# A change to a kernel

A Trainium2 kernel in Tile. Each change is traced through the code before it is run; then its result is given, and at the end why.

## The inputs

From the reference program:

~~~python
D_MODEL = 1024
BATCH = 1
SEQ = 2048
DEPTH = 2
GRID_W = 64
CTX_LEN = 256
N_MIXERS = 3
NORM_EPS = 1e-6
A_WIDTH = 2 * D_MODEL
A_CHUNK = 128
A_GROUPS = 8
B_WIDTH = 2 * D_MODEL
B_WINDOWS = (2, 4, 8, 16)
B_GROUP_W = B_WIDTH // len(B_WINDOWS)
C_HEAD_DIM = 64
C_Q_HEADS = D_MODEL // C_HEAD_DIM
C_KV_HEADS = C_Q_HEADS // 4
C_GROUP = C_Q_HEADS // C_KV_HEADS
C_QW = C_Q_HEADS * C_HEAD_DIM
C_KVW = C_KV_HEADS * C_HEAD_DIM
C_WINDOW = 128
C_BLOCK = 128
ROPE_THETA = 10000.0
kernel_name = 'hybrid_gmlp_pool_swa_prefix_dit'
_first_inputs = setup_inputs
_narrow_inputs = setup_inputs
~~~

The reference program's inputs, by name, type and shape:

~~~text
x: float32 [1, 2048, 1024]
c: float32 [1, 1024]
ctx: float32 [1, 256, 1024]
c_ctx: float32 [1024]
ada_w: float32 [2, 1024, 3072]
ada_b: float32 [2, 3072]
norm_g: float32 [2, 1024]
final_g: float32 [1024]
gmlp_w_in: float32 [1, 1024, 6144]
gmlp_vnorm_g: float32 [1, 2048]
gmlp_vnorm_b: float32 [1, 2048]
gmlp_w_s: float32 [1, 8, 128, 128]
gmlp_b_s: float32 [1, 8, 128]
gmlp_w_out: float32 [1, 2048, 1024]
pool_w_in: float32 [1, 1024, 4096]
pool_w_grp: float32 [1, 4, 512, 512]
pool_scale: float32 [1, 2048]
pool_w_out: float32 [1, 2048, 1024]
attn_w_in: float32 [0, 1024, 2560]
attn_sink: float32 [0, 16]
attn_w_out: float32 [0, 1024, 1024]
~~~

## The kernel

This version passes the check below.

~~~python
from collections import deque
from contextlib import ExitStack
from functools import partial
import numpy as np
import concourse.bass as bass
import concourse.tile as tile
from concourse import mybir
from concourse.masks import make_identity
from concourse._compat import with_exitstack
F32 = mybir.dt.float32
F32R = mybir.dt.float32r
AF = mybir.ActivationFunctionType
ALU = mybir.AluOpType
P = 128
D = 1024
L = 2048
KD = D // P
NC = 16
TB = 512
W2 = 2 * TB
WIN = (2, 4, 8, 16)
EPS = 1e-6
SMALL = (("c", KD), ("ada_b0", 24), ("ada_b1", 24), ("norm_g0", KD), ("norm_g1", KD),
         ("vn_g", NC), ("vn_b", NC), ("pool_scale", NC), ("final_g", KD))
NPAIR = 10
LAST = ((W2 - 8, 388), (W2 + 380, 388), (W2 + 768, 256))
class Stream:
    LEAD = 4
    def __init__(self):
        self.jobs, self.ready, self.loaded, self.made, self.ahead = [], {}, 0, 0, 3
    def add(self, *jobs):
        self.jobs.extend(jobs)
        return list(range(len(self.jobs) - len(jobs), len(self.jobs)))
    def make(self, n=1):
        for _ in range(n):
            while self.loaded < min(len(self.jobs), self.made + 1 + self.LEAD):
                load = self.jobs[self.loaded][0]
                if load is not None:
                    load()
                self.loaded += 1
            if self.made < len(self.jobs):
                self.ready[self.made] = self.jobs[self.made][1]()
                self.made += 1
    def get(self, i):
        self.make(max(0, i + self.ahead + 1 - self.made))
        return self.ready[i]
@with_exitstack
def hybrid_kernel(ctx: ExitStack, tc: tile.TileContext, a: dict):
    nc = tc.nc
    cst = ctx.enter_context(tc.tile_pool(name="cst", bufs=1))
    big = ctx.enter_context(tc.tile_pool(name="big", bufs=1))
    pair_pool = ctx.enter_context(tc.tile_pool(name="pair", bufs=NPAIR))
    raw_pool = ctx.enter_context(tc.tile_pool(name="raw", bufs=4))
    sp = ctx.enter_context(tc.tile_pool(name="sp", bufs=2))
    ps = ctx.enter_context(tc.tile_pool(name="ps", bufs=8, space=bass.MemoryType.PSUM))
    dram = ctx.enter_context(tc.tile_pool(name="dram", bufs=1, space=bass.MemoryType.DRAM))
    wf_d = dram.tile([8, 2, P, 2, 4, P], F32, name="wf_d")
    t_d = dram.tile([2, 8, 2, P, W2], F32, name="t_d")
    x1_d = dram.tile([KD, P, L], F32, name="x1_d")
    x2_d = dram.tile([KD, P, W2], F32, name="x2_d")
    s_d = dram.tile([NC, P, L], F32, name="s_d")
    y_d = dram.tile([NC, P, L], F32, name="y_d")
    mx_d = dram.tile([NC, P, L], F32, name="mx_d")
    gs_d = dram.tile([NC, P, L], F32, name="gs_d")
    hs_d = dram.tile([4, 4, P, TB], F32, name="hs_d")
    bt_d = dram.tile([P, L], F32, name="bt_d")
    BIG = {"A": 6, "V": 4, "Q": 2, "X": 2}
    def bigtile(tag, dtype=F32R, name="big"):
        return big.tile([P, W2 * 2], dtype, name=name, tag=tag, bufs=BIG[tag])
    wk = None
    WK = {}
    def work(tag, width=512):
        return wk.tile([P, WK[tag][0]], F32, name=tag, tag=tag, bufs=WK[tag][1])[:, 0:width]
    def bank(name="ps"):
        return ps.tile([P, 512], F32, name=name, tag="ps")
    def part(pair, *idx):
        return tuple(t[idx] for t in pair)
    every = slice(None)
    def mm3(out, w, x, first, last):
        nc.tensor.matmul(out, w[0], x[0], start=first, stop=False)
        nc.tensor.matmul(out, w[0], x[1], start=False, stop=False)
        nc.tensor.matmul(out, w[1], x[0], start=False, stop=last)
    def put(pair, src):
        nc.scalar.copy(pair[0], src)
        nc.vector.tensor_sub(pair[1], src, pair[0].bitcast(F32))
    side = deque()
    def do_side(n=1000):
        for _ in range(min(n, len(side))):
            side.popleft()()
    st = Stream()
    def st_load(dst, src):
        st.last = nc.sync.dma_start(dst, src).ins
    def load(dst, src):
        with tc.issue_after(st.last):
            nc.sync.dma_start(dst, src)
    def new_pair():
        return (pair_pool.tile([P, 512], F32R, name="whi", tag="whi"),
                pair_pool.tile([P, 512], F32R, name="wlo", tag="wlo"))
    def raw_tile():
        return raw_pool.tile([P, W2], F32, name="raw", tag="raw")
    def split(src):
        p = new_pair()
        put(p, src)
        return p
    def half_jobs(src, step=W2):
        box = []
        def load():
            box.append(raw_tile())
            for o in range(0, W2, step):
                st_load(box[0][:, o:o + step], src()[:, o:o + step])
        return (load, lambda: split(box[0][:, 0:512])), (None, lambda: split(box[0][:, 512:W2]))
    def halves(src, step=W2):
        return st.add(*half_jobs(src, step))
    ORDER = (1, 2, 4, 6, 7, 5, 3)
    def unit_jobs(q):
        m = {}
        def load():
            r1, r2 = r = [raw_tile(), raw_tile()]
            for kh in range(2):
                st_load(r[kh], q(kh))
            m["b"] = r1[:, 0:512], r1[:, 512:W2], r2[:, 0:512], r2[:, 512:W2]
        def j1():
            return split(m["b"][0])
        def j2():
            return split(m["b"][2])
        def j4():
            b11, b12, b21, b22 = m["b"]
            nc.vector.tensor_sub(b11, b12, b11)
            m["t2"] = work("t2")
            nc.vector.tensor_sub(m["t2"], b22, b11)
            nc.vector.tensor_sub(b21, b21, m["t2"])
            return split(b21)
        def j7():
            b11, b12, b21, b22 = m["b"]
            nc.vector.tensor_sub(b12, b22, b12)
            return split(b12)
        return [(load, j1), (None, j2), (None, j4), (None, lambda: split(m["t2"])), (None, j7),
                (None, lambda: split(m["b"][0])), (None, lambda: split(m["b"][3]))]
    def unit_jobs_made(m, c, q):
        src = ((q, 0, 0), (q, 1, 0), (t_d, 1, 0), (t_d, 1, 1), (t_d, 0, 1), (t_d, 0, 0), (q, 1, 1))
        jobs, box = [], []
        for i, (t, kh, nh) in enumerate(src):
            o = (i % 2) * 512
            def load(i=i, o=o, t=t, kh=kh, nh=nh):
                if i % 2 == 0:
                    box.append(raw_tile())
                src = t_d[m, c, kh] if t is t_d else q(kh)
                st_load(box[-1][:, o:o + 512], src[:, nh * 512:nh * 512 + 512])
            jobs.append((load, lambda i=i, o=o: split(box[i // 2][:, o:o + 512])))
        return jobs
    def two_units(u, g, mixed):
        n = 3 if mixed else len(ORDER)
        i = st.add(*u[:n], *g[:n], *u[n:], *g[n:])
        m = len(ORDER) + n
        return dict(zip(ORDER, i[:n] + i[2 * n:m])), dict(zip(ORDER, i[n:2 * n] + i[m:]))
    def wf(c, kh):
        return wf_d[c, kh].rearrange("p h k n -> p (h k n)")
    def half_job(src):
        box = []
        def load():
            box.append(raw_tile()[:, 0:512])
            st_load(box[0], src())
        return st.add((load, lambda: split(box[0])))[0]
    def fusion_jobs(g):
        rhs, lhs = [], [[], []]
        for kh in range(2):
            for cc in range(4):
                if kh == 0 and cc % 2 == 0:
                    rhs += halves(lambda cc=cc: a["pool_grp"][g, cc // 2], 512 if g == 0 and cc == 0 else W2)
                lhs[kh].append(half_job(lambda kh=kh, cc=cc: a["pool_wpT"][g, cc, :, kh * 512:kh * 512 + 512]))
        return rhs, lhs
    def v_jobs():
        return [[j for i in range(4) for j in halves(lambda n=n, i=i: a["g_wv"][n, i])] for n in range(4)]
    def ug_jobs():
        return [two_units(unit_jobs(lambda kh, c=c: a["g_wu"][c, kh]), unit_jobs(lambda kh, c=c: a["g_wg"][c, kh]), c == 0)
                for c in range(8)]
    def y0_job(c, b):
        box = []
        def load():
            box.append(work("s"))
            st_load(box[0], y_d[c, :, b * TB:(b + 1) * TB])
        return load, lambda: split(box[0])
    def c_jobs(y, w):
        jobs = []
        for c in range(0, NC, 2):
            h = [half_jobs(lambda c=c: w[c]) for c in (c, c + 1)]
            i = st.add(y(c), h[0][0], y(c + 1), h[1][0], h[0][1], h[1][1])
            jobs.append(((i[0], i[2]), (i[1], i[3]), (i[4], i[5])))
        return jobs
    def c0_jobs(b):
        return c_jobs(lambda c: y0_job(c, b), a["g_wo"])
    def y1_job(c, t0, n, pair):
        box = []
        def load():
            for src in (mx_d, gs_d):
                box.append(work("g", n))
                st_load(box[-1], src[c, :, t0:t0 + n])
        def make():
            mx, gs = box
            nc.vector.scalar_tensor_tensor(mx, mx, psc[:, c:c + 1], gs, ALU.mult, ALU.mult)
            p = pair()
            put(p, mx)
            return p
        return load, make
    def c1_jobs(t0, n):
        return c_jobs(lambda c: y1_job(c, t0, n, lambda: part(new_pair(), every, slice(0, n))), a["p_wo"])
    def c2_jobs(t0, n):
        held = []
        def y(c):
            def pair():
                if c % 4 == 0:
                    tag = ("V", "V", "Q", "X")[c // 4]
                    held.append((bigtile(tag), bigtile(tag)))
                return part(held[c // 4], every, slice((c % 4) * 512, (c % 4) * 512 + n))
            return st.add(y1_job(c, t0, n, pair))
        def w(c, h):
            return [half_job(lambda: a["p_wo"][c][:, h * 512:h * 512 + 512])]
        ys, ws = [], [[], []]
        for c in range(NC):
            ys += y(c)
            ws[0] += w(c, 0)
        for c in range(NC):
            ws[1] += w(c, 1)
        return ys, ws
    jf = [fusion_jobs(g) for g in range(4)]
    jv = [v_jobs() for _ in range(2)]
    jug = [ug_jobs()]
    jc0 = [c0_jobs(0)]
    jv += [v_jobs() for _ in range(2)]
    jc0.append(c0_jobs(1))
    jug.append(ug_jobs())
    jc0 += [c0_jobs(2), c0_jobs(3)]
    def pg_jobs():
        return [two_units(unit_jobs_made(0, c, partial(wf, c)),
                          unit_jobs_made(1, c, lambda kh, c=c: a["p_wg"][c, kh]), False) for c in range(8)]
    FIRST = ((0, 508), (508, 508))
    jpg = [pg_jobs()]
    jc1 = [c1_jobs(*s) for s in FIRST]
    jpg.append(pg_jobs())
    jc2 = [c2_jobs(*s) for s in LAST]
    l0_stack = ExitStack()
    wk = l0_stack.enter_context(tc.tile_pool(name="wk0", bufs=1))
    WK.update(g=(512, 9), s=(512, 4), th=(512, 2), t2=(512, 2), ra=(512, 1), x=(512, 3))
    st.ahead = 4
    st.get(0)
    smalls = cst.tile([P, sum(w for _, w in SMALL)], F32, name="smalls")
    nc.gpsimd.dma_start(smalls, a["smalls"])
    small, o = {}, 0
    for name, w in SMALL:
        small[name] = smalls[:, o:o + w]
        o += w
    c_sb, vg, vb, psc, fg = (small[n] for n in ("c", "vn_g", "vn_b", "pool_scale", "final_g"))
    ada_b = [small[f"ada_b{i}"] for i in range(2)]
    norm_g = [small[f"norm_g{i}"] for i in range(2)]
    ident = cst.tile([P, P], F32, name="ident")
    make_identity(nc, ident)
    ones = cst.tile([P, P], F32, name="ones")
    nc.gpsimd.memset(ones, 1.0)
    nhalf = cst.tile([P, 4], F32, name="nhalf")
    nc.gpsimd.memset(nhalf, -0.5)
    for t in (vg, vb, psc):
        nc.gpsimd.tensor_scalar_mul(t, t, 0.5)
    warm = bank("warm")
    for i in range(10):
        nc.tensor.matmul(warm[:, 0:P], ones, ones, start=True, stop=True)
    th8 = cst.tile([P, KD], F32, name="th8")
    nc.scalar.activation(th8, c_sb, AF.Tanh, scale=0.5)
    cond = cst.tile([P, KD], F32, name="cond")
    nc.vector.scalar_tensor_tensor(cond, th8, 1.0, c_sb, ALU.add, ALU.mult)
    nc.vector.tensor_scalar_mul(cond, cond, 0.5)
    mod = [cst.tile([P, 24], F32, name=f"mod{i}") for i in range(2)]
    acol = [cst.tile([P, KD], F32, name=f"acol{i}") for i in range(2)]
    def ahead(n, fetch, places=2):
        got = []
        def get(i):
            while len(got) < min(n, i + 1 + places):
                got.append(fetch(len(got)))
            return got[i]
        return get
    def ada_steps(i, g0, ng, raw, acc_tile):
        box = []
        cols = slice(g0 * P, (g0 + ng) * P)
        def fetch(k):
            r = raw()[:, 0:ng * P]
            load(r, a["ada_w"][i, k, :, cols])
            return r
        row = ahead(KD, fetch)
        def step(k):
            if k == 0:
                box.append(acc_tile())
            acc = box[0][:, 0:ng * P]
            r = row(k)
            if k == 0:
                nc.vector.tensor_scalar_mul(acc, r, cond[:, 0:1])
            else:
                nc.vector.scalar_tensor_tensor(acc, r, cond[:, k:k + 1], acc, ALU.mult, ALU.add)
        def last():
            acc = box[0]
            pm = bank("pm")
            for m in range(ng):
                nc.tensor.matmul(pm[:, m:m + 1], acc[:, m * P:(m + 1) * P], ones[:, 0:1], start=True, stop=True)
            s = slice(g0, g0 + ng)
            nc.vector.tensor_add(mod[i][:, s], pm[:, 0:ng], ada_b[i][:, s])
            if g0 < 16 <= g0 + ng:
                nc.vector.scalar_tensor_tensor(acol[i], mod[i][:, KD:2 * KD], 1.0, norm_g[i], ALU.add, ALU.mult)
        return [partial(row, 0)] + [partial(step, k) for k in range(KD)] + [last]
    def ada_late(i, *gs):
        return [f for g in gs for f in ada_steps(i, g, 4, lambda: work("x"), lambda: work("ra"))]
    def rsqrt(out, v, tmp):
        pw, cols = v.shape
        power = nc.gpsimd.tensor_tensor(out, v, nhalf[:pw, 0:cols], ALU.pow).ins
        nc.vector.tensor_mul(tmp, out, out)
        nc.vector.tensor_mul(tmp, tmp, v)
        nc.vector.tensor_scalar(tmp, tmp, -0.5, 1.5, ALU.mult, ALU.add)
        nc.vector.tensor_mul(out, out, tmp)
        return power
    class Rms:
        def __init__(self, n, acc, sq):
            self.n, self.acc_tag, self.sq_tag = n, acc, sq
        def square(self, x, first):
            n = self.n
            if first:
                self.acc = work(self.acc_tag, n)
                nc.scalar.activation(self.acc, x, AF.Square)
            else:
                sq = work(self.sq_tag, n)
                nc.scalar.activation(sq, x, AF.Square)
                nc.vector.tensor_add(self.acc, self.acc, sq)
        def root(self):
            n = self.n
            nt = (n + P - 1) // P
            pc = bank("pss")
            for t in range(nt):
                w = min(P, n - t * P)
                nc.tensor.matmul(pc[:w, t:t + 1], self.acc[:, t * P:t * P + w], ones[:, 0:1], start=True, stop=True)
            msq = sp.tile([P, 4], F32, name="msq")
            self.r = sp.tile([P, 4], F32, name="r0")
            tmp = sp.tile([P, 4], F32, name="r1")
            for lo_t, hi_t, w in ((0, n // P, P), (n // P, nt, n % P)):
                if hi_t > lo_t:
                    s = slice(lo_t, hi_t)
                    nc.vector.tensor_scalar(msq[:w, s], pc[:w, s], 1.0 / D, EPS, ALU.mult, ALU.add)
                    self.pow = rsqrt(self.r[:w, s], msq[:w, s], tmp[:w, s])
        def diagonals(self):
            n = self.n
            self.dg = []
            for o in range(0, n, P):
                w = min(P, n - o)
                dg = self.acc[:w, o:o + w]
                nc.vector.tensor_scalar_mul(dg, ident[:w, :w], self.r[:w, o // P:o // P + 1])
                self.dg.append(dg)
        def spread(self, keep=False):
            n = self.n
            pr = bank("pr")
            for t, dg in enumerate(self.dg):
                w = min(P, n - t * P)
                nc.tensor.matmul(pr[:, t * P:t * P + w], ones[:w, :], dg, start=True, stop=True)
            if keep:
                self.out = pr[:, 0:n]
                return
            self.out = sp.tile([P, 512], F32, name="rrow", tag="rrow", bufs=2)[:, 0:n]
            nc.scalar.copy(self.out, pr[:, 0:n])
        def steps(self, row):
            def step(d):
                self.square(row(d), d == 0)
            return [partial(step, d) for d in range(KD)] + [self.root, self.diagonals, self.spread]
    def src0(b):
        return lambda d: a["xT"][d, :, b * TB:(b + 1) * TB]
    def src1(b):
        return lambda d: x1_d[d, :, b * TB:(b + 1) * TB]
    def fetched_rms(src, n, acc, sq, wait=0):
        rms = Rms(n, acc, sq)
        def fetch(d):
            x = work(sq, n)
            load(x, src(d))
            return x
        row = ahead(KD, fetch)
        def step(d):
            x = row(d)
            if d == 0:
                rms.square(x, True)
            else:
                nc.scalar.activation(x, x, AF.Square)
                nc.vector.tensor_add(rms.acc, rms.acc, x)
        pause = [lambda: None] * wait
        return rms, ([partial(row, 0)] + [partial(step, d) for d in range(KD)] + pause
                     + [rms.root] + pause + [rms.diagonals] + pause + [rms.spread])
    QN = {"A11": ("A", 0), "A12": ("A", 0), "A22": ("A", 0), "A21": ("Q", 0),
          "S1": ("V", 0), "S3": ("V", 0), "S2": ("Q", 0), "S4": ("X", 0)}
    class Rows:
        def __init__(self, i, src, rms):
            self.i, self.src, self.rms, self.q = i, src, rms, {}
        def quarter(self, name, k):
            if name not in self.q:
                tag = QN[name][0]
                self.q[name] = (bigtile(tag, name=name), bigtile(tag, name=name))
            return part(self.q[name], every, slice(k * 512, k * 512 + 512))
        def fetch(self, half, d, tile_of):
            x = tile_of()
            load(x, self.src[half](d))
            return x
        def modulate(self, half, d, x):
            i = self.i
            nc.vector.tensor_mul(x, x, self.rms[half].out)
            nc.scalar.activation(x, x, AF.Identity, bias=mod[i][:, d:d + 1], scale=acol[i][:, d:d + 1])
        def half_steps(self, half, rows=None):
            row = rows.__getitem__ if rows is not None else ahead(KD, lambda d: self.fetch(half, d, lambda: work("g")))
            def step(d):
                x = row(d)
                self.modulate(half, d, x)
                put(self.quarter(f"A{half + 1}{d // 4 + 1}", d % 4), x)
            return [partial(row, 0)] + [partial(step, d) for d in range(KD)]
        def sum_steps(self, tile_of, quarters=()):
            xs = {}
            def fetch(k):
                if quarters:
                    xs[k] = [self.fetch(h, kh * 4 + k, tile_of) for h in range(2) for kh in range(2)]
            def mods(k):
                if not quarters:
                    xs[k] = []
                    for name in ("A11", "A12", "A21", "A22"):
                        hi, lo = self.quarter(name, k)
                        xs[k].append(tile_of())
                        nc.vector.tensor_add(xs[k][-1], hi.bitcast(F32), lo.bitcast(F32))
                    return
                if k < 3:
                    fetch(k + 1)
                for j, x in enumerate(xs[k]):
                    self.modulate(j // 2, (j % 2) * 4 + k, x)
            def one(k):
                h11, h12, h21, h22 = xs[k]
                for name, x in (("A11", h11), ("A12", h12), ("A22", h22)):
                    if name in quarters:
                        put(self.quarter(name, k), x)
                s = h22
                nc.vector.tensor_add(s, h21, h22)
                put(self.quarter("S1", k), s)
            def two(k):
                h11, h12, h21, s = xs[k]
                nc.vector.tensor_sub(s, s, h11)
                put(self.quarter("S2", k), s)
                nc.vector.tensor_sub(h21, h11, h21)
                put(self.quarter("S3", k), h21)
            def three(k):
                h11, h12, h21, s = xs[k]
                nc.vector.tensor_sub(h12, h12, s)
                put(self.quarter("S4", k), h12)
            return [partial(fetch, 0)] + [partial(f, k) for k in range(4) for f in (mods, one, two, three)]
        def early_sums(self):
            def make(k):
                x = []
                for name in ("A11", "A12", "A21", "A22"):
                    hi, lo = self.quarter(name, k)
                    x.append(work("g"))
                    nc.vector.tensor_add(x[-1], hi.bitcast(F32), lo.bitcast(F32))
                h11, h12, h21, h22 = x
                nc.vector.tensor_add(h22, h21, h22)
                nc.vector.tensor_sub(h21, h11, h21)
                nc.vector.tensor_sub(h11, h22, h11)
                nc.vector.tensor_sub(h12, h12, h11)
                for j, t in enumerate((h11, h21, h22, h12)):
                    nc.gpsimd.dma_start(hs_d[j, k], t)
            names = [(name, j, k) for j, name in enumerate(("S2", "S3", "S1", "S4")) for k in range(4)]
            def fetch(i):
                x = work("x")
                load(x, hs_d[names[i][1], names[i][2]])
                return x
            row = ahead(len(names), fetch)
            def take(i):
                x = row(i)
                put(self.quarter(names[i][0], names[i][2]), x)
            return [partial(make, k) for k in range(4)], [partial(row, 0)] + [partial(take, i) for i in range(len(names))]
        def operand(self, name):
            return [self.quarter(name, k) for k in range(4)]
    NAME = {1: "A11", 6: "S2", 2: "A12", 7: "S3", 4: "A22", 5: "S1", 3: "S4"}
    def unit(rows, idx, dest, done):
        o11, o12, o21, o22 = dest
        held = []
        def step(pn, pace=1):
            w = st.get(idx[pn])
            x = rows.operand(NAME[pn])
            b = bank("pu")
            for k in range(4):
                mm3(b, part(w, every, slice(k * P, (k + 1) * P)), x[k], k == 0, k == 3)
            if pn == 1:
                nc.scalar.copy(o12, b)
            elif pn == 2:
                nc.vector.tensor_add(o11, o12, b)
                done(0)
            elif pn == 4:
                held.append(b)
            elif pn == 6:
                nc.vector.tensor_add(o12, o12, b)
            elif pn == 7:
                nc.vector.tensor_add(o22, o12, b)
                nc.vector.tensor_add(o21, o22, held[0])
                done(2)
            elif pn == 5:
                nc.vector.tensor_add(o22, o22, b)
                nc.vector.tensor_add(o12, o12, b)
                done(3)
            else:
                nc.vector.tensor_add(o12, o12, b)
                done(1)
            do_side(pace)
        return step
    def fuse(g):
        rhs, lhs = jf[g]
        stores = []
        for kh in range(2):
            pf = [bank("pf") for _ in range(4)]
            for cc in range(4):
                x = st.get(rhs[cc])
                w = st.get(lhs[kh][cc])
                for k in range(4):
                    mm3(pf[k], part(w, every, slice(k * P, (k + 1) * P)), x, cc == 0, cc == 3)
                do_side(1 if g < 3 else 5)
            t = bigtile("QAVV"[g], F32, "fst")
            for kk in range(4):
                dst = t[:, kk * 512:kk * 512 + 512]
                nc.scalar.copy(dst, pf[kk])
                stores.append(partial(
                    nc.gpsimd.dma_start,
                    wf_d[(g % 2) * 4:(g % 2) * 4 + 4, kh, :, g // 2, kk, :].rearrange("j p n -> p j n"),
                    dst.rearrange("p (j n) -> p j n", j=4)))
        return stores
    def sum_quarters(m, c, q):
        box = []
        def fetch():
            for kh in range(2):
                for o in (0, 512):
                    box.append(work("g"))
                    load(box[-1], q(kh)[:, o:o + 512])
        def sums():
            b11, b12, b21, b22 = box
            nc.vector.tensor_sub(b11, b12, b11)
            nc.vector.tensor_sub(b12, b22, b12)
            nc.vector.tensor_sub(b22, b22, b11)
            nc.vector.tensor_sub(b21, b21, b22)
            for j in range(4):
                nc.gpsimd.dma_start(t_d[m, c, j // 2, :, (j % 2) * 512:(j % 2) * 512 + 512], box[j])
        return [fetch, sums]
    def paired(jobs):
        f = [g for t in jobs for g in t]
        return f[:1] + [g for i in range(1, len(f) - 1, 2) for g in (f[i + 1], f[i])] + f[-1:]
    xb = []
    def row_start(d):
        if d == len(xb):
            xb.append(work("g"))
            load(xb[d], src0(0)(d))
        return xb[d]
    rms0 = [Rms(TB, "ra", "x")]
    ada = ada_steps(0, 0, 16, lambda: bigtile("V", F32, "araw"), lambda: bigtile("X", F32, "aacc"))
    rs = rms0[0].steps(row_start)
    rows = Rows(0, [src0(0), src0(1)], rms0)
    rest = lambda: None
    side.extend([ada[0], rs[0], rs[1], ada[1], rs[2], rest, ada[2], rs[3], rs[4], ada[3], rs[5], rest, ada[4], rs[6], rs[7], rest, ada[5],
                 rest, ada[6], rs[8], rest, ada[7], rs[9], rest, ada[8], rs[10], ada[9]] + rows.half_steps(0, xb))
    def late(f):
        with tc.issue_after(rms0[0].pow):
            f()
    for g in range(4):
        stores = fuse(g)
        side.extend(partial(late, f) for f in stores)
    do_side()
    def spatial_steps(first):
        box = []
        def fetch():
            box.extend((bigtile("X", F32, "bt"), bigtile("X", F32, "wsT")[:, 0:W2]))
            load(box[1], a["w_sT"])
            if not first:
                load(box[0], bt_d)
        def make():
            bt, wsT = box
            bsb = raw_tile()
            load(bsb, a["b_s"].broadcast_to([P, 8 * P]))
            nc.gpsimd.tensor_scalar_mul(bsb, bsb, 0.5)
            for q in range(2):
                pw = bank("pw")
                nc.tensor.matmul(pw, ones, wsT[:, q * 512:q * 512 + 512], start=True, stop=True)
                for g in range(4 * q, 4 * q + 4):
                    for c in (2 * g, 2 * g + 1):
                        nc.vector.scalar_tensor_tensor(
                            bt[:, c * P:(c + 1) * P], pw[:, (g % 4) * P:(g % 4 + 1) * P], vb[:, c:c + 1],
                            bsb[:, g * P:(g + 1) * P], ALU.mult, ALU.add)
            nc.gpsimd.dma_start(bt_d, bt)
        return box, [fetch, make] if first else [fetch]
    def a_phase(b, rows, sgu):
        st.ahead = 2
        half = b % 2
        h = rows.operand(f"A{half + 1}1") + rows.operand(f"A{half + 1}2")
        v = [bigtile("V", F32, "v") for _ in range(4)]
        bst = [sp.tile([P, 4, 6], F32, name="bst", tag="bst", bufs=4) for _ in range(4)]
        pace = (len(side) + 13) // 14
        for n in range(4):
            for t in range(4):
                pv = bank("pv")
                for k in range(KD):
                    w = st.get(jv[b][n][k])
                    mm3(pv, part(h[k], every, slice(t * P, (t + 1) * P)), w, k == 0, k == KD - 1)
                    if t == 3 and k < 6 and n < 3:
                        st.make()
                nc.scalar.activation(v[t][:, n * 512:(n + 1) * 512], pv, AF.Gelu_apprx_tanh)
                nc.vector.bn_stats(bst[t][:, n, :], v[t][:, n * 512:(n + 1) * 512])
                if n == 3:
                    mv = sp.tile([P, 2], F32, name="mv", tag="mv", bufs=2)
                    nc.vector.bn_aggr(mv, bst[t].rearrange("p a b -> p (a b)"))
                    ve = sp.tile([P, 1], F32, name="ve", tag="ve", bufs=2)
                    nc.vector.tensor_scalar_add(ve, mv[:, 1:2], EPS)
                    rs = sp.tile([P, 1], F32, name="rs", tag="rs", bufs=2)
                    rt = sp.tile([P, 1], F32, name="rt", tag="rt", bufs=2)
                    rsqrt(rs, ve, rt)
                    sh = sp.tile([P, 1], F32, name="sh", tag="sh", bufs=2)
                    nc.vector.tensor_scalar(sh, mv[:, 0:1], rs, -1.0, ALU.mult, ALU.mult)
                    nc.vector.tensor_scalar(v[t][:, 0:W2], v[t][:, 0:W2], mv[:, 0:1], rs, ALU.subtract, ALU.mult)
                    nc.scalar.activation(v[t][:, W2:2 * W2], v[t][:, W2:2 * W2], AF.Identity, bias=sh, scale=rs)
                do_side(pace)
        do_side()
        bt, wsT = sgu
        for c0 in (0, 8):
            pb = [bank("psp") for _ in range(8)]
            for ts in ((0, 1, 2), (3,)):
                for i, p in enumerate(pb):
                    c = c0 + i
                    for t in ts:
                        nc.tensor.matmul(p[:, t * P:(t + 1) * P], v[t][:, c * P:(c + 1) * P],
                                         wsT[:, (c // 2) * P:(c // 2 + 1) * P], start=True, stop=True)
                    if ts[0] == 3:
                        s = work("g")
                        nc.vector.scalar_tensor_tensor(
                            s.rearrange("p (t m) -> p t m", t=4), p.rearrange("p (t m) -> p t m", t=4), vg[:, c:c + 1],
                            bt[:, c * P:(c + 1) * P].rearrange("p (o m) -> p o m", o=1).broadcast_to([P, 4, P]),
                            ALU.mult, ALU.add)
                        eng = nc.gpsimd if i % 2 else nc.scalar
                        eng.dma_start(s_d[c, :, b * TB:(b + 1) * TB], s)
    def b_phase0(bb, rows, pace):
        st.ahead = 4
        pos = lambda c, j: (c + 8 * (j % 2), bb * W2 + (j // 2) * TB)
        for c in range(8):
            gu = [work("g") for _ in range(4)]
            u = unit(rows, jug[bb][c][0], gu, lambda j: nc.scalar.activation(gu[j], gu[j], AF.Gelu_apprx_tanh))
            if c > 0:
                for pn in ORDER:
                    u(pn)
            gt = [work("g") for _ in range(4)]
            ss = {}
            for j in (0, 2, 3, 1):
                cc, t0 = pos(c, j)
                ss[j] = work("s")
                load(ss[j], s_d[cc, :, t0:t0 + TB])
            def gate(j):
                cc, t0 = pos(c, j)
                s, th = ss[j], work("th")
                nc.scalar.activation(th, gt[j], AF.Tanh, scale=0.5)
                nc.vector.scalar_tensor_tensor(th, th, 1.0, gt[j], ALU.add, ALU.mult)
                nc.vector.tensor_mul(s, s, gu[j])
                nc.vector.tensor_mul(s, s, th)
                nc.gpsimd.dma_start(y_d[cc, :, t0:t0 + TB], s)
            g = unit(rows, jug[bb][c][1], gt, gate)
            if c > 0:
                for pn in ORDER:
                    g(pn)
                continue
            for pns, n in ((ORDER[:3], pace), (ORDER[3:], 1)):
                for f in (u, g):
                    for pn in pns:
                        f(pn, n)
        do_side()
    def residual(d, x, po, gate, turns=True):
        g = gate[:, 16 + d:17 + d]
        if d % 2 == 0 or not turns:
            nc.vector.scalar_tensor_tensor(x, po, g, x, ALU.mult, ALU.add)
        else:
            t = work("th", x.shape[1])
            nc.scalar.activation(t, po, AF.Copy, scale=g)
            nc.vector.tensor_add(x, x, t)
    def c_phase(jobs, t0, n, x_src, gate, tag, store):
        st.ahead = 4
        po = []
        pace = (len(side) + NC - 5) // (NC - 4)
        def fetch(d):
            x = work("x" if d % 5 < 3 else tag, n)
            load(x, x_src[d, :, t0:t0 + n])
            return x
        row = ahead(KD, fetch, 4)
        for c2, (iy, *iw) in enumerate(jobs):
            for d in range(KD):
                if c2 == 0:
                    po.append(bank("po"))
                for j in range(2):
                    w, y = st.get(iw[d // 4][j]), st.get(iy[j])
                    mm3(po[d][:, 0:n], part(w, every, slice((d % 4) * P, (d % 4 + 1) * P)), y,
                        c2 + j == 0, c2 + j == NC // 2)
                if d % 4 == 3:
                    do_side(pace)
            if c2 == NC // 2 - 2:
                row(0)
        for d in range(KD):
            x = row(d)
            residual(d, x, po[d][:, 0:n], gate)
            nc.gpsimd.dma_start(store[d, :, t0:t0 + n], x)
    def c_phase0(b):
        c_phase(jc0[b], b * TB, TB, a["xT"], mod[0], "s", x1_d)
    tsum = [sum_quarters(1, c, lambda kh, c=c: a["p_wg"][c, kh]) for c in range(8)]
    tsum += [sum_quarters(0, c, partial(wf, c)) for c in range(8)]
    sgu, spatial = spatial_steps(True)
    rms, steps = fetched_rms(src0(1), TB, "ra", "x", 3)
    rms0.append(rms)
    side.extend(spatial[:1] + steps + rows.half_steps(1) + spatial[1:])
    do_side(2)
    a_phase(0, rows, sgu)
    early, sums = rows.early_sums()
    side.extend(early + ada_late(0, 16, 20))
    a_phase(1, rows, sgu)
    rms0 = []
    for b in (2, 3):
        rms, steps = fetched_rms(src0(b), TB, "ra", "x", 5)
        rms0.append(rms)
        side.extend(steps)
    side.extend(ada_late(1, 0, 4, 8))
    side.extendleft(reversed(sums))
    b_phase0(0, rows, 3)
    rows = Rows(0, [src0(2), src0(3)], rms0)
    side.extend(rows.half_steps(0) + paired(tsum[0:3]))
    c_phase0(0)
    sgu, spatial = spatial_steps(False)
    side.extend(spatial + rows.half_steps(1) + paired(tsum[3:6]))
    do_side(2)
    a_phase(2, rows, sgu)
    side.extend(paired(tsum[6:10]))
    a_phase(3, rows, sgu)
    side.extend(rows.sum_steps(lambda: work("g")) + paired(tsum[10:12]))
    c_phase0(1)
    rms1 = []
    for b in (0, 1):
        rms, steps = fetched_rms(src1(b), TB, "ra", "x", 8)
        rms1.append(rms)
        side.extend(steps)
    side.extend(ada_late(1, 12, 16, 20))
    b_phase0(1, rows, 1)
    side.extend(paired(tsum[12:16]))
    c_phase0(2)
    rows = Rows(1, [src1(0), src1(1)], rms1)
    side.extend(rows.sum_steps(lambda: work("g"), ("A11", "A12", "A22")))
    c_phase0(3)
    do_side()
    l0_stack.close()
    wk = ctx.enter_context(tc.tile_pool(name="wk1", bufs=1))
    WK.update(pc=(1048, 3), sw=(1048, 2), g=(512, 6), th=(512, 1), ra=(512, 1), x=(512, 3))
    keep = cst.tile([P, NC, 16], F32, name="keep")
    edge_l = cst.tile([P, 4, 8], F32, name="edge_l")
    edge_r = cst.tile([P, 4, 8], F32, name="edge_r")
    for i, w in enumerate(WIN):
        for t in range(w // 2):
            nc.gpsimd.memset(edge_l[:, i, t:t + 1], w / (t + w // 2))
        for t in range(w // 2 - 1):
            nc.gpsimd.memset(edge_r[:, i, t:t + 1], w / (w - 1 - t))
    def pool_steps(bb, c, pc):
        lo, no = (16, W2 - 8) if bb == 0 else (8, W2 + 8)
        gi = c // 4
        win = WIN[gi]
        box = [pc, 1, lo - win // 2 + 1, lo + no + win // 2 - 1]
        steps = []
        def add():
            cur, width, a0, a1 = box
            dst = work("sw", 1048)
            if width == 1:
                nc.vector.tensor_add(dst[:, a0:a1], cur[:, a0 - 1:a1 - 1], cur[:, a0:a1])
            else:
                hh = width // 2
                a0, a1 = a0 + hh, a1 - hh
                nc.vector.tensor_add(dst[:, a0:a1], cur[:, a0 - hh:a1 - hh], cur[:, a0 + hh:a1 + hh])
            box[:] = [dst, 2 * width, a0, a1]
        def last():
            cur = box[0]
            if bb == 0:
                nc.vector.tensor_mul(cur[:, lo:lo + win // 2], cur[:, lo:lo + win // 2], edge_l[:, gi, :win // 2])
            elif win > 2:
                e, m = lo + no, win // 2 - 1
                nc.vector.tensor_mul(cur[:, e - m:e], cur[:, e - m:e], edge_r[:, gi, :m])
            mx = cur[:, lo:lo + no]
            nc.vector.scalar_tensor_tensor(mx, mx, 1.0 / win, pc[:, lo:lo + no], ALU.mult, ALU.subtract)
            t0 = 0 if bb == 0 else W2 - 8
            nc.gpsimd.dma_start(mx_d[c, :, t0:t0 + no], mx)
        w = 1
        while w < win:
            steps.append(add)
            w *= 2
        return steps + [last]
    def b_phase1(bb, rows):
        st.ahead = 4
        for c in range(8):
            pcs = [work("pc", 1048) for _ in range(2)]
            for pc, cc in zip(pcs, (c, c + 8)):
                if bb == 0:
                    nc.gpsimd.memset(pc[:, 0:16], 0.0)
                else:
                    nc.gpsimd.tensor_copy(pc[:, 0:16], keep[:, cc, :])
                    nc.gpsimd.memset(pc[:, 1040:1048], 0.0)
            dest = [pcs[j % 2][:, 16 + (j // 2) * TB:16 + (j // 2) * TB + TB] for j in range(4)]
            def pooled(j):
                if j == 1 or j == 2:
                    i = j % 2
                    cc = c + 8 * i
                    if bb == 0:
                        nc.gpsimd.tensor_copy(keep[:, cc, :], pcs[i][:, 1024:1040])
                    side.extendleft(reversed(pool_steps(bb, cc, pcs[i])))
            u = unit(rows, jpg[bb][c][0], dest, pooled)
            for pn in ORDER:
                u(pn)
            gt = [work("g") for _ in range(4)]
            def gate(j):
                cc, t0 = c + 8 * (j % 2), bb * W2 + (j // 2) * TB
                th = work("th")
                nc.scalar.activation(th, gt[j], AF.Tanh, scale=0.5)
                nc.vector.scalar_tensor_tensor(gt[j], th, 1.0, gt[j], ALU.add, ALU.mult)
                nc.gpsimd.dma_start(gs_d[cc, :, t0:t0 + TB], gt[j])
            g = unit(rows, jpg[bb][c][1], gt, gate)
            for pn in ORDER:
                g(pn, 2)
        do_side()
    def final_out(rms, x, d, t0, n, eng):
        nc.vector.scalar_tensor_tensor(x, x, fg[:, d:d + 1], rms.out, ALU.mult, ALU.mult)
        eng.dma_start(a["out"][d, :, t0:t0 + n], x)
    b_phase1_side = []
    rms1 = []
    for b in (2, 3):
        rms, steps = fetched_rms(src1(b), TB, "ra", "x", 8)
        rms1.append(rms)
        b_phase1_side += steps
    side.extend(b_phase1_side)
    b_phase1(0, rows)
    rows = Rows(1, [src1(2), src1(3)], rms1)
    wide = []
    def half_wide():
        if not wide:
            t = work("pc", 1048)
            wide.extend((t[:, 524:524 + 512], t[:, 0:512]))
        return wide.pop()
    sums = rows.sum_steps(half_wide, ("A11", "A12", "A22"))
    side.extend(sums[:8])
    c_phase(jc1[0], *FIRST[0], x1_d, mod[1], "g", x2_d)
    side.extend(sums[8:])
    c_phase(jc1[1], *FIRST[1], x1_d, mod[1], "g", x2_d)
    def final_steps(t0, n):
        src = lambda d: x2_d[d, :, t0:t0 + n]
        rms, steps = fetched_rms(src, n, "ra", "x", 5)
        def fetch(d):
            x = work("x", n)
            load(x, src(d))
            return x
        row = ahead(KD, fetch)
        return steps + [(lambda d=d: final_out(rms, row(d), d, t0, n, nc.gpsimd)) for d in range(KD)]
    for s in FIRST:
        side.extend(final_steps(*s))
    b_phase1(1, rows)
    st.ahead = 4
    for j, (t0, n) in enumerate(LAST):
        iy, iw = jc2[j]
        tiles = [work(tag, 1048) for tag in ("pc", "pc", "pc", "sw")]
        xt = [tiles[d // 2][:, (d % 2) * n:(d % 2) * n + n] for d in range(KD)]
        rms = Rms(n, "ra", "x")
        last = j == len(LAST) - 1
        for dh in range(2):
            for d in range(4 * dh, 4 * dh + 4):
                nc.scalar.dma_start(xt[d], x1_d[d, :, t0:t0 + n])
            po = [bank("po") for _ in range(4)]
            for c in range(0, NC, 2):
                for i in range(4):
                    for cc in (c, c + 1):
                        mm3(po[i][:, 0:n], part(st.get(iw[dh][cc]), every, slice(i * P, (i + 1) * P)), st.get(iy[cc]),
                            cc == 0, cc == NC - 1)
                    if i % 2:
                        do_side(1)
            for i in range(4):
                d = 4 * dh + i
                residual(d, xt[d], po[i][:, 0:n], mod[1], not last)
                rms.square(xt[d], d == 0)
        do_side()
        engs = (nc.sync, nc.scalar) if last else (nc.gpsimd, nc.gpsimd)
        pause = [] if last else [lambda: None] * 3
        side.extend(pause + [rms.root] + pause + [rms.diagonals] + pause + [partial(rms.spread, last)]
                    + [partial(final_out, rms, xt[d], d, t0, n, engs[d % 2]) for d in range(KD)])
    do_side()
def _layouts(i):
    def cols(v):
        return v.reshape(-1, P).T
    w = i["gmlp_w_in"][0]
    pw = i["pool_w_in"][0]
    def quarters(m):
        return m.reshape(2, 4, P, 2, 8, P).transpose(4, 0, 2, 3, 1, 5).reshape(8, 2, P, W2)
    r = {
        "xT": i["x"][0].T.reshape(KD, P, L),
        "ada_w": i["ada_w"].reshape(2, KD, P, 3 * D),
        "g_wu": quarters(w[:, 0:2048]),
        "g_wv": w[:, 2048:4096].reshape(4, 2, P, 4, 512).transpose(3, 0, 2, 1, 4).reshape(4, 4, P, W2),
        "g_wg": quarters(w[:, 4096:6144]),
        "g_wo": i["gmlp_w_out"][0].reshape(NC, P, D),
        "w_sT": i["gmlp_w_s"][0].transpose(2, 0, 1).reshape(P, 8 * P),
        "b_s": i["gmlp_b_s"][0].reshape(1, 8 * P),
        "pool_wpT": pw[:, 0:2048].T.reshape(4, 4, P, W2),
        "pool_grp": i["pool_w_grp"][0].reshape(4, 2, 2, P, 512).transpose(0, 1, 3, 2, 4).reshape(4, 2, P, W2),
        "p_wg": quarters(pw[:, 2048:4096]),
        "p_wo": i["pool_w_out"][0].reshape(NC, P, D),
    }
    s = {"c": i["c"][0], "vn_g": i["gmlp_vnorm_g"][0], "vn_b": i["gmlp_vnorm_b"][0],
         "pool_scale": i["pool_scale"][0], "final_g": i["final_g"]}
    for j in range(2):
        s[f"ada_b{j}"], s[f"norm_g{j}"] = i["ada_b"][j], i["norm_g"][j]
    r["smalls"] = np.concatenate([cols(s[name]) for name, _ in SMALL], axis=1)
    return r
def kernel(**inputs):
    import numpy as _np
    import concourse.bacc as _bacc
    import concourse.tile as _tile
    from concourse import mybir as _mybir
    from concourse.bass_utils import run_bass_kernel_spmd as _run
    nc = _bacc.Bacc("TRN2", target_bir_lowering=False, num_devices=1, dynamic_dma_scratch_size=4096)
    arrays, aps = {}, {}
    for name, v in _layouts({k: _np.asarray(v) for k, v in inputs.items()}).items():
        v = _np.ascontiguousarray(v)
        arrays[f"in_{name}"] = v
        aps[name] = nc.dram_tensor(f"in_{name}", v.shape, _mybir.dt.from_np(v.dtype), kind="ExternalInput").ap()
    aps["out"] = nc.dram_tensor("out_0", (KD, P, L), F32, kind="ExternalOutput").ap()
    with _tile.TileContext(nc) as tc:
        hybrid_kernel(tc, aps)
    r = _run(nc, [arrays], core_ids=[0])
    out = r.results[0]["out_0"]
    return _np.ascontiguousarray(out.reshape(D, L).T)[None]
~~~

## The check

Each version is built for the chip and then run in the instruction-level simulator with its race detector on. The run must end, and the outputs must be finite and agree with the reference within bounds. A version can fail by a data race, a semaphore race, a deadlock, NaN or inf, wrong values, a read of memory that it has not written, or a refusal by the build. The simulator fills memory that was never written with NaN and refuses most reads of bytes that still belong to an earlier tile. Tile gives a tile its slot at its first write; tiles of one tag take their slots in the order in which the code first writes them, while other ready work may be reordered; a deadlock over slots is found when the kernel is built.

## Change 1, to the kernel above

~~~diff
--- before.py
+++ after.py
@@ -76,10 +76,10 @@
     def part(pair, *idx):
         return tuple(t[idx] for t in pair)
     every = slice(None)
-    def mm3(out, w, x, first, last):
-        nc.tensor.matmul(out, w[0], x[0], start=first, stop=False)
-        nc.tensor.matmul(out, w[0], x[1], start=False, stop=False)
-        nc.tensor.matmul(out, w[1], x[0], start=False, stop=last)
+    def mm3(out, w, x, first, last, onto=False):
+        nc.tensor.matmul(out, w[0], x[0], start=first and not onto, stop=False, skip_group_check=onto)
+        nc.tensor.matmul(out, w[0], x[1], start=False, stop=False, skip_group_check=onto)
+        nc.tensor.matmul(out, w[1], x[0], start=False, stop=last, skip_group_check=onto)
     def put(pair, src):
         nc.scalar.copy(pair[0], src)
         nc.vector.tensor_sub(pair[1], src, pair[0].bitcast(F32))
@@ -111,7 +111,7 @@
         return (load, lambda: split(box[0][:, 0:512])), (None, lambda: split(box[0][:, 512:W2]))
     def halves(src, step=W2):
         return st.add(*half_jobs(src, step))
-    ORDER = (1, 2, 4, 6, 7, 5, 3)
+    ORDER = (1, 2, 6, 5, 7, 3, 4)
     def unit_jobs(q):
         m = {}
         def load():
@@ -123,21 +123,21 @@
             return split(m["b"][0])
         def j2():
             return split(m["b"][2])
-        def j4():
+        def j6():
             b11, b12, b21, b22 = m["b"]
             nc.vector.tensor_sub(b11, b12, b11)
-            m["t2"] = work("t2")
-            nc.vector.tensor_sub(m["t2"], b22, b11)
-            nc.vector.tensor_sub(b21, b21, m["t2"])
-            return split(b21)
+            t2 = work("t2")
+            nc.vector.tensor_sub(t2, b22, b11)
+            nc.vector.tensor_sub(b21, b21, t2)
+            return split(t2)
         def j7():
             b11, b12, b21, b22 = m["b"]
             nc.vector.tensor_sub(b12, b22, b12)
             return split(b12)
-        return [(load, j1), (None, j2), (None, j4), (None, lambda: split(m["t2"])), (None, j7),
-                (None, lambda: split(m["b"][0])), (None, lambda: split(m["b"][3]))]
+        return [(load, j1), (None, j2), (None, j6), (None, lambda: split(m["b"][0])), (None, j7),
+                (None, lambda: split(m["b"][3])), (None, lambda: split(m["b"][2]))]
     def unit_jobs_made(m, c, q):
-        src = ((q, 0, 0), (q, 1, 0), (t_d, 1, 0), (t_d, 1, 1), (t_d, 0, 1), (t_d, 0, 0), (q, 1, 1))
+        src = ((q, 0, 0), (q, 1, 0), (t_d, 1, 1), (t_d, 0, 0), (t_d, 0, 1), (q, 1, 1), (t_d, 1, 0))
         jobs, box = [], []
         for i, (t, kh, nh) in enumerate(src):
             o = (i % 2) * 512
@@ -149,7 +149,7 @@
             jobs.append((load, lambda i=i, o=o: split(box[i // 2][:, o:o + 512])))
         return jobs
     def two_units(u, g, mixed):
-        n = 3 if mixed else len(ORDER)
+        n = 2 if mixed else len(ORDER)
         i = st.add(*u[:n], *g[:n], *u[n:], *g[n:])
         m = len(ORDER) + n
         return dict(zip(ORDER, i[:n] + i[2 * n:m])), dict(zip(ORDER, i[n:2 * n] + i[m:]))
@@ -458,9 +458,9 @@
                 nc.vector.tensor_sub(h21, h11, h21)
                 nc.vector.tensor_sub(h11, h22, h11)
                 nc.vector.tensor_sub(h12, h12, h11)
-                for j, t in enumerate((h11, h21, h22, h12)):
+                for j, t in enumerate((h11, h22, h21, h12)):
                     nc.gpsimd.dma_start(hs_d[j, k], t)
-            names = [(name, j, k) for j, name in enumerate(("S2", "S3", "S1", "S4")) for k in range(4)]
+            names = [(name, j, k) for j, name in enumerate(("S2", "S1", "S3", "S4")) for k in range(4)]
             def fetch(i):
                 x = work("x")
                 load(x, hs_d[names[i][1], names[i][2]])
@@ -474,34 +474,33 @@
             return [self.quarter(name, k) for k in range(4)]
     NAME = {1: "A11", 6: "S2", 2: "A12", 7: "S3", 4: "A22", 5: "S1", 3: "S4"}
     def unit(rows, idx, dest, done):
-        o11, o12, o21, o22 = dest
-        held = []
+        o11, o12, _, o22 = dest
+        banks = {}
+        home = {1: "u", 6: "u", 7: "u", 4: "u", 2: "v", 5: "w", 3: "w"}
         def step(pn, pace=1):
             w = st.get(idx[pn])
             x = rows.operand(NAME[pn])
-            b = bank("pu")
+            onto = home[pn] in banks
+            b = banks.setdefault(home[pn], None if onto else bank("pu"))
             for k in range(4):
-                mm3(b, part(w, every, slice(k * P, (k + 1) * P)), x[k], k == 0, k == 3)
+                mm3(b, part(w, every, slice(k * P, (k + 1) * P)), x[k], k == 0, k == 3, onto)
             if pn == 1:
+                nc.scalar.copy(o11, b)
+            elif pn == 2:
+                nc.vector.tensor_add(o11, o11, b)
+                done(0, o11)
+            elif pn == 6:
                 nc.scalar.copy(o12, b)
-            elif pn == 2:
-                nc.vector.tensor_add(o11, o12, b)
-                done(0)
-            elif pn == 4:
-                held.append(b)
-            elif pn == 6:
+            elif pn == 5:
+                nc.scalar.copy(o22, b)
+            elif pn == 7:
+                nc.vector.tensor_add(o22, o22, b)
+                done(3, o22)
+            elif pn == 3:
                 nc.vector.tensor_add(o12, o12, b)
-            elif pn == 7:
-                nc.vector.tensor_add(o22, o12, b)
-                nc.vector.tensor_add(o21, o22, held[0])
-                done(2)
-            elif pn == 5:
-                nc.vector.tensor_add(o22, o22, b)
-                nc.vector.tensor_add(o12, o12, b)
-                done(3)
+                done(1, o12)
             else:
-                nc.vector.tensor_add(o12, o12, b)
-                done(1)
+                done(2, b)
             do_side(pace)
         return step
     def fuse(g):
@@ -638,21 +637,21 @@
         pos = lambda c, j: (c + 8 * (j % 2), bb * W2 + (j // 2) * TB)
         for c in range(8):
             gu = [work("g") for _ in range(4)]
-            u = unit(rows, jug[bb][c][0], gu, lambda j: nc.scalar.activation(gu[j], gu[j], AF.Gelu_apprx_tanh))
+            u = unit(rows, jug[bb][c][0], gu, lambda j, o: nc.scalar.activation(gu[j], o, AF.Gelu_apprx_tanh))
             if c > 0:
                 for pn in ORDER:
                     u(pn)
-            gt = [work("g") for _ in range(4)]
+            gt = [work("g"), work("g"), None, work("g")]
             ss = {}
-            for j in (0, 2, 3, 1):
+            for j in (0, 3, 1, 2):
                 cc, t0 = pos(c, j)
                 ss[j] = work("s")
                 load(ss[j], s_d[cc, :, t0:t0 + TB])
-            def gate(j):
+            def gate(j, o):
                 cc, t0 = pos(c, j)
                 s, th = ss[j], work("th")
-                nc.scalar.activation(th, gt[j], AF.Tanh, scale=0.5)
-                nc.vector.scalar_tensor_tensor(th, th, 1.0, gt[j], ALU.add, ALU.mult)
+                nc.scalar.activation(th, o, AF.Tanh, scale=0.5)
+                nc.vector.scalar_tensor_tensor(th, th, 1.0, o, ALU.add, ALU.mult)
                 nc.vector.tensor_mul(s, s, gu[j])
                 nc.vector.tensor_mul(s, s, th)
                 nc.gpsimd.dma_start(y_d[cc, :, t0:t0 + TB], s)
@@ -661,7 +660,7 @@
                 for pn in ORDER:
                     g(pn)
                 continue
-            for pns, n in ((ORDER[:3], pace), (ORDER[3:], 1)):
+            for pns, n in ((ORDER[:2], pace), (ORDER[2:], 1)):
                 for f in (u, g):
                     for pn in pns:
                         f(pn, n)
@@ -798,7 +797,9 @@
                     nc.gpsimd.tensor_copy(pc[:, 0:16], keep[:, cc, :])
                     nc.gpsimd.memset(pc[:, 1040:1048], 0.0)
             dest = [pcs[j % 2][:, 16 + (j // 2) * TB:16 + (j // 2) * TB + TB] for j in range(4)]
-            def pooled(j):
+            def pooled(j, o):
+                if j == 2:
+                    nc.scalar.copy(dest[2], o)
                 if j == 1 or j == 2:
                     i = j % 2
                     cc = c + 8 * i
@@ -809,11 +810,11 @@
             for pn in ORDER:
                 u(pn)
             gt = [work("g") for _ in range(4)]
-            def gate(j):
+            def gate(j, o):
                 cc, t0 = c + 8 * (j % 2), bb * W2 + (j // 2) * TB
                 th = work("th")
-                nc.scalar.activation(th, gt[j], AF.Tanh, scale=0.5)
-                nc.vector.scalar_tensor_tensor(gt[j], th, 1.0, gt[j], ALU.add, ALU.mult)
+                nc.scalar.activation(th, o, AF.Tanh, scale=0.5)
+                nc.vector.scalar_tensor_tensor(gt[j], th, 1.0, o, ALU.add, ALU.mult)
                 nc.gpsimd.dma_start(gs_d[cc, :, t0:t0 + TB], gt[j])
             g = unit(rows, jpg[bb][c][1], gt, gate)
             for pn in ORDER:
~~~

### Trace

1. Hunks in order.
- `mm3` gains `onto`: it clears `start` and passes `skip_group_check`.
- `ORDER` becomes (1, 2, 6, 5, 7, 3, 4).
- `unit_jobs`: `j4` becomes `j6`, `t2` becomes local, and the job list is permuted (tags `raw`, `t2`, `whi`, `wlo`).
- `unit_jobs_made`: the `src` order changes (reads of `t_d`).
- `two_units`: the mixed prefix goes from 3 to 2.
- `early_sums`: slots 1 and 2 of `hs_d` swap, and so do S1 and S3 in `names` (big tag V).
- `unit`: up to three banks per unit, `u`, `v`, `w`; products 6, 7, 4 add onto `u` and product 3 onto `w`. `done` receives a source.
- `b_phase0`: `gt` has three tiles, `ss` loads in the order 0, 3, 1, 2, `gate` reads `o`, and the split is `ORDER[:2]`/`ORDER[2:]`.
- `b_phase1`: `pooled` copies `o` for j 2, and `gate` reads `o`.

2. Is the algebra right?
- Bank `u` holds M1, then M1+M6, then +M7, then +M4. Bank `w` holds M5, then M5+M3.
- `o11` = M1+M2.
- `o22` = M5 + (M1+M6+M7).
- `o12` = (M1+M6) + (M5+M3).
- The fourth result is M1+M6+M7+M4.
- The old code gave the same four sums: `o22` from `o12 + b` at 7 plus 5, and `o21` from that U3 plus `held[0]`.
- The algebra agrees.

3. Do the accumulate flags hold? Product 1 begins with `start=True` on a whole bank of 512 columns, which sets the bits there. Product 6 has `start` False in all three matmuls, so it adds. The Trainium skill's PSUM page says that bits outlast `last_mm`, and that a synchronised mid-group read is allowed. No other start falls in that bank while tile `u` lives, because `ps` tiles are one bank each. The copy `nc.scalar.copy(o12, b)` reads `u` before product 7 writes it; both are accesses of one tile, which Tile orders. How the builder treats `skip_group_check` is not printed.

4. Do the weights line up with `ORDER`?
- `unit_jobs` makes B11, then B21 (before `j6` alters it).
- `j6` sets b11 = T1, t2 = T2 and b21 = T4, and returns T2 for 6.
- Then come `b[0]` = T1 for 5, `j7` = T3 for 7, `b[3]` = B22 for 3 and `b[2]` = T4 for 4.
- `sum_quarters` stores T1, T3, T4, T2 at (0,0), (0,1), (1,0), (1,1). The new `src` reads (1,1), (0,0), (0,1), q(1,1), (1,0), which is T2, T1, T3, B22, T4.
- `two_units` mixed: u gets i[0:2]+i[4:9] and g gets i[2:4]+i[9:14], the same order as the loop `ORDER[:2]`, `ORDER[2:]`. These match.

5. Are the new operands legal? For j 2, `o` is a bank. `nc.scalar.activation(th, o, ...)` reads PSUM, and `scalar_tensor_tensor(th, th, 1.0, o, ...)` has one PSUM tensor. `nc.scalar.copy(dest[2], o)` writes SBUF before the pool steps are queued. `gt[2]` is None in `b_phase0` and `unit` drops that entry as `_`. In `b_phase1`, `gt[2]` is first written by the `scalar_tensor_tensor`. Nothing illegal.

6. Do the `s` slots (4) still turn over? Gates fire at positions 2, 5, 6 and 7 of the unit, as before. The look-ahead `y0_job` tiles of c 0 and 1 meet the same release positions. Loads in the order 0, 3, 1, 2 follow the gates. Bank lives are `u` across one unit, with `v`, `w` and few side banks among 8. No cycle shows.

7. Who writes the S operands of the first super-block, and when? `early_sums` returns `sums`: `[partial(row, 0)]` plus 16 takes, 17 items. The takes are S2 at 0–3, S1 at 4–7, S3 at 8–11 and S4 at 12–15. The swap in `hs_d` agrees: `h11` = S2, `h22` = S1, `h21` = S3, `h12` = S4. The items sit at the head of `side` through `side.extendleft(reversed(sums))`; `side` had been emptied by the `do_side()` inside `a_phase(1, ...)`. They are consumed only by `do_side(pace)` at the end of each `step`, inside `b_phase0(0, rows, 3)`, a line the diff leaves alone.

8. Count for c = 0. Old split: `ORDER[:3]` for u and g is 6 steps at 3, or 18 items, so all 17 were issued before any S operand was read. New split: `ORDER[:2]` is 4 steps at 3, or 12 items: row 0 and takes 0–10. From then on the pace is 1, with f = u first:
- u6 reads S2 (takes 0–3, present); item 13 follows, take 11.
- u5 reads S1 (4–7, present); item 14 follows, take 12.
- u7 reads S3 (8–11, present); item 15 follows, take 13.
- u3 reads S4, which needs takes 12–15. Only 12 and 13 are issued.

9. Does anything else fill S4 quarters 2 and 3 before u3? `rows.operand("S4")` calls `quarter`, which finds the pair made by take 12 and merely slices `k * 512:k * 512 + 512`. Its columns 1024:2048 are written solely by takes 14 and 15, issued after u3 and u4 respectively. `ahead` prefetches only the `x` loads, not the `put`. `st.get` inside the step runs weight jobs, not `side`.

So `mm3(b, ..., x[2], ...)` and the same for `x[3]` are traced before their writers. Tile orders accesses as the code traces them, so the later put becomes a write after read and no wait can put it first. Both S4 tiles take tag X, whose two slots earlier held `bt` and `wsT`; the unwritten columns still hold those tiles' bytes.

10. Remaining places. In `b_phase0(1, rows, 1)` the S operands come from `sum_steps`, queued before `c_phase0(1)`. Its pace is ceil(len/12), over 16 half-group calls per pair loop, so they are drained before the phase. Both `b_phase1` calls are likewise preceded by queued `sum_steps` in a `c_phase`, or by a full `do_side()`. No second early read appears.

11. Weighing. The sums, banks and flags hold up. The one fault is that the shorter mixed prefix issues 12 side items where S4 at u3 needs 17, and 15 are out. It does not depend on scheduling, since trace order fixes it. The forecast is that the simulator refuses the read of S4 columns 1024 onward as another tile's bytes. NaN, or wrong values, would be the form only if those bytes were let through.

Verdict before the run: it reads memory that it has not written, or goes out of bounds (chance of passing: 4 in 100).

### Result

The version deadlocked.

~~~text
DeadlockException: Deadlock detected!
Tile pc_14836 (needed by I-14838, InstMemset from kernel.py::795) is waiting for a slot of tag 'pc' (without tag= or offset=, a tile's tag is its name) of pool 'wk1' (bufs=3); all of that tag's slots are held by pc_14515, pc_14516, pc_14835.
Tile sw_14685 (needed by I-14686, InstTensorTensor from kernel.py::771) is waiting for a slot of tag 'sw' (without tag= or offset=, a tile's tag is its name) of pool 'wk1' (bufs=2); all of that tag's slots are held by sw_14638, sw_14660.
Tile whi_15497 (needed by I-15499, InstTensorCopy from kernel.py::84) is waiting for a slot of tag 'whi' (without tag= or offset=, a tile's tag is its name) of pool 'pair' (bufs=10); all of that tag's slots are held by whi_14840, whi_14860, whi_14879, whi_15101, whi_15149, whi_15169, whi_15188, whi_15410, whi_15458, whi_15478.
Tile raw_15552 (needed by I-15553, InstDMACopy from kernel.py::92) is waiting for a slot of tag 'raw' (without tag= or offset=, a tile's tag is its name) of pool 'raw' (bufs=4); all of that tag's slots are held by raw_15408, raw_15431, raw_15476, raw_15514.
If the tiles on a line above must be live at the same time, raise bufs= for their tag or give some of them another tag.
  line 926, in kernel: with _tile.TileContext(nc) as tc:
~~~

## Trying a fix

Lines 771 and 795 belong to b_phase1(0, ...). Product 3 now calls pooled(1), queues pcs[1]'s steps and runs one add; product 4 then puts pcs[0]'s steps in front. At c = 4 the windows are 4 and 16: sw_14638 is likely pcs[1]'s first sum and sw_14660 pcs[0]'s first. sw_14685, pcs[0]'s second, needs a slot, but sw_14638's reader must first obtain a later sw tile. So pc_14515 and pc_14516 stay held. The new ORDER with the old extendleft set it off. At j = 2 both rows are complete, so queueing both chains there keeps them whole within two slots. Before the simulator, steps 8 and 9 hold too: 12 items precede u6. Pace 4 gives 16, and u6 issues the seventeenth, ahead of S4's read.

~~~diff
--- before.py
+++ after.py
@@ -719,5 +719,5 @@
     side.extend(ada_late(1, 0, 4, 8))
     side.extendleft(reversed(sums))
-    b_phase0(0, rows, 3)
+    b_phase0(0, rows, 4)
     rows = Rows(0, [src0(2), src0(3)], rms0)
     side.extend(rows.half_steps(0) + paired(tsum[0:3]))
@@ -801,6 +801,5 @@
                 if j == 2:
                     nc.scalar.copy(dest[2], o)
-                if j == 1 or j == 2:
-                    i = j % 2
+                for i in (0, 1) if j == 2 else ():
                     cc = c + 8 * i
                     if bb == 0:
~~~

No step now runs between the two queueings, so one chain finishes before the other starts, and each holds at most two sw tiles. At most 8 pool items meet 15 side turns before the next c. Take 15 is issued after u6, before u3 reads S4. Risks left are a slot cycle in the later b_phase1(1) handover to c2_jobs, and the untested accumulation onto a stopped bank; both look sound on recount. Chance of passing: 82 in 100.

The patched version passed the check.

The run confirms that the patched build finds no deadlock and gives right values in the simulator; it was not run on a chip. Neither hunk was tested alone, so the pace of 4 is not proven necessary by a run. Line 771 lies in `pool_steps`, not in `b_phase1`. The patch cures the fault. It gives up starting the chain of `pcs[1]` right after product 3. Raising bufs for `sw` is another place, if space allows.

## Why change 1 failed

First writes of a tag keep code order, as the check states, so two chains on two slots must not be interleaved where the second needs two live tiles before the first, which holds one, may go on.

In the passing kernel `pooled(2)` came at product 7. At c = 4 to 7, products 7 and 5 issued both adds of `pcs[0]` before `pooled(1)`, leaving `last`, which takes no new tile.

Trace order also decides the S4 read: a `put` traced after a product cannot supply it.

On a chip. The build stops while the instructions are being ordered, so no program exists and nothing reaches a chip.

The trace in hindsight. Step 6 went wrong: it checked `s` and the banks, then said "No cycle shows". Step 5 looked at `pooled` only for operand legality. No step visited tag `sw` or ran `side.extendleft(reversed(pool_steps(bb, cc, pcs[i])))` under the new `ORDER`. Step 1 noted for `pooled` only the new copy at j 2, not that j 2 now comes after j 1.

The second fault, steps 7 to 9, recounts correctly. No run shows it, because the build stopped first, and the patched version does not have it. Step 9 is loose in one detail: `wsT` is loaded only into `[:, 0:W2]`, so columns 1024 onward of its slot hold nothing that `wsT` wrote. Step 11 was wrong to call the early read "The one fault": a build deadlock was there too, and it precedes any simulated read.

To carry over. When a reordering changes which callback pushes work to the front of a side queue, replay the queue across both callbacks and count the live tiles of each tag, using first-write order. Do this for every tag the queued steps allocate, before ranking a fault met only at run time.
